# A change to a kernel

A Trainium2 kernel in raw Bass. Each change is traced through the code before it is run; then its result is given, and at the end why.

## The inputs

From the reference program:

~~~python
D_MODEL = 1024
BATCH = 1
SEQ = 1024
DEPTH = 1
DEC_BATCH = 1
DEC_SEQ = 32
PAST_LEN = 128
CHUNK = 64
Q_BLOCK = 128
RET_HEADS = 4
RET_DK = 128
RET_DV = 256
DA_HEADS = 4
DA_DK = 128
DA_DV = 256
D_FF = 2816
CONV_W = 3
PLE_DIM = 256
ROPE_THETA = 10000.0
EPS = 1e-6
RET_QK = RET_HEADS * RET_DK
RET_V = RET_HEADS * RET_DV
DA_QK = DA_HEADS * 2 * DA_DK
DA_V = DA_HEADS * DA_DV
IN_WIDTHS = (RET_QK, RET_QK, RET_V, RET_V, DA_QK, DA_QK, DA_V, D_MODEL, D_MODEL)
D_IN = sum(IN_WIDTHS)
SPLIT_IDX = [int(v) for v in np.cumsum(IN_WIDTHS)[:-1]]
kernel_name = 'hybrid_retention_diffattn_stream_step'
_drawn_inputs = setup_inputs
def setup_inputs(seed: int = 0) -> dict:
    key = jax.random.key(seed)
    ks = iter(jax.random.split(key, 32))
    def nrm(shape, scale):
        return jax.random.normal(next(ks), shape, jnp.float32) * scale
    def gain(shape):
        return 1.0 + nrm(shape, 0.02)
    return {
        'x_prompt': nrm((BATCH, SEQ, D_MODEL), 1.0),
        'x_sample': nrm((DEC_BATCH, DEC_SEQ, D_MODEL), 1.0),
        'cache_k': nrm((DEPTH, DEC_BATCH, PAST_LEN, DA_HEADS, 2, DA_DK), 1.0),
        'cache_v': nrm((DEPTH, DEC_BATCH, PAST_LEN, DA_HEADS, DA_DV), 1.0),
        'state_ret': nrm((DEPTH, DEC_BATCH, RET_HEADS, RET_DK, RET_DV), 0.3),
        'state_conv': nrm((DEPTH, DEC_BATCH, CONV_W - 1, 2 * D_FF), 1.0),
        'p_prompt': nrm((DEPTH, BATCH, SEQ, PLE_DIM), 1.0),
        'p_sample': nrm((DEPTH, DEC_BATCH, DEC_SEQ, PLE_DIM), 1.0),
        'g_mix': gain((DEPTH, D_MODEL)),
        'w_in': nrm((DEPTH, D_MODEL, D_IN), D_MODEL ** -0.5),
        'g_qn': gain((DEPTH, DA_DK)),
        'g_kn': gain((DEPTH, DA_DK)),
        'lam_q1': nrm((DEPTH, DA_DK), 0.1),
        'lam_k1': nrm((DEPTH, DA_DK), 0.1),
        'lam_q2': nrm((DEPTH, DA_DK), 0.1),
        'lam_k2': nrm((DEPTH, DA_DK), 0.1),
        'g_dnorm': gain((DEPTH, DA_DV)),
        'w_ret_br': nrm((DEPTH, RET_V, D_MODEL), RET_V ** -0.5),
        'w_da_br': nrm((DEPTH, DA_V, D_MODEL), DA_V ** -0.5),
        'w_out': nrm((DEPTH, D_MODEL, D_MODEL), D_MODEL ** -0.5),
        'g_ffn': gain((DEPTH, D_MODEL)),
        'w_up': nrm((DEPTH, D_MODEL, 2 * D_FF), D_MODEL ** -0.5),
        'conv_w': nrm((DEPTH, CONV_W, 2 * D_FF), CONV_W ** -0.5),
        'conv_b': nrm((DEPTH, 2 * D_FF), 0.02),
        'w_down': nrm((DEPTH, D_FF, D_MODEL), D_FF ** -0.5),
        'g_ple': gain((DEPTH, D_MODEL)),
        'w_ple_gate': nrm((DEPTH, D_MODEL, D_MODEL), D_MODEL ** -0.5),
        'w_ple': nrm((DEPTH, PLE_DIM, D_MODEL), PLE_DIM ** -0.5),
    }
def setup_inputs(seed=0):
    import zlib
    import numpy as np
    out = dict(_drawn_inputs(seed))
    spreads = {}
    factors = {'g_qn': 6.474, 'g_dnorm': 6.877, 'g_ffn': 2.92, 'conv_b': 4.584, 'g_ple': 8.0}
    for name, (base, spread) in spreads.items():
        noise = np.random.default_rng([zlib.crc32(name.encode()), seed]).standard_normal(out[name].shape)
        drawn = base * np.exp(spread * noise) if base else spread * noise
        out[name] = __import__('jax').numpy.asarray(drawn.astype(out[name].dtype))
    for name, factor in factors.items():
        out[name] = (out[name] * factor).astype(out[name].dtype)
    return out
~~~

## The kernel

This version passes the check below. Parts that the changes do not touch are left out, as marked.

~~~python
import math
from contextlib import ExitStack
import concourse.bass as bass
from concourse import mybir
F32 = mybir.dt.float32
F32R = mybir.dt.float32r
ALU = mybir.AluOpType
ACT = mybir.ActivationFunctionType
AX_X = mybir.AxisListType.X
P = 128
D = 1024
KT = D // P
NP = 1024
NS = 32
NT = NP + NS
PAST = 128
TILES = NP // P + 1
LAST = TILES - 1
THIRD = NT // 3
HEADS = 4
DK, DV = 128, 256
FF = 2816
FT = FF // P
GAP = 2
UW = NT + 2 * GAP
# ... lines 26 to 29 left out
SLOTS = 8
RAW = 4
C_RQ, C_RK, C_RV, C_RG, C_DQ, C_DK, C_DV, C_GA = 0, 512, 1024, 2048, 3072, 4096, 5120, 6144
GATES = 24
FIRST = 12
# ... lines 35 to 37 left out
U_UP = U_B + 24
U_DOWN = U_UP + 2 * FT
U_PLE = U_DOWN + 3 * 24
# ... lines 41 to 43 left out
A_PLE = A_UP + 2 * FT
# ... lines 45 to 51 left out
PRE_B1, PRE_FFN, PRE_PLE = TILES, TILES + 8, TILES + 32
USED_B1, USED_B2, USED_UP = 0, 7, 14
PG_SLOTS = (6, 7, 3)
# ... lines 55 to 57 left out
def rows(i):
    return P if i < LAST else NS
def kernel_program(nc, t):
    with ExitStack() as ctx:
# ... lines 62 to 67 left out
        w_raw = sb("w_raw", [P, RAW, 8 * P])
        w_hi = sb("w_hi", [P, SLOTS, 8 * P], F32R)
        w_lo = sb("w_lo", [P, SLOTS, 8 * P], F32R)
# ... lines 71 to 74 left out
        full = sb("full", [P, KT * NT])
        scr = sb("scr", [P, 6 * UW])
        ident = sb("ident", [P, P])
# ... lines 78 to 84 left out
        ps = ctx.enter_context(nc.psum_tensor("ps", [P, 8, 512], F32))
# ... lines 86 to 89 left out
        def ahi(k):
            return a_hi[:, k * NT:(k + 1) * NT]
# ... lines 92 to 97 left out
        def row(j, n=NT):
            return scr[:, j * UW:j * UW + n]
# ... lines 100 to 124 left out
        k_t_at = f.at
        k_t = f.take(2 * (NT + PAST)).rearrange("p (m n) -> p m n", m=2)
# ... lines 127 to 139 left out
        hc = full[:, 1536 + 2368 + 2560 + 512:1536 + 2368 + 2560 + 512 + HC]
        kd = k_t[:, 0, 0:3 * P].rearrange("p (b n) -> p b n", b=3)
        s_m = k_t[:, 0, 384:640].rearrange("p (b n) -> p b n", b=2)
        qk_t = k_t[:, 1, 0:512].rearrange("p (b n) -> p b n", b=2)
        q_d = k_t[:, 1, 512:768].rearrange("p (b n) -> p b n", b=2)
        gate_row = scr[:, 512 + 2 * 512 + 1024:512 + 2 * 512 + 1024 + NT]
        s_p, s_s = e0[:, 0:DV], e0[:, DV:2 * DV]
        names = """const_in gain_in vec_in xt_st gain_tr gain_ev vec_tr vec_ev lam_m lam_s lam_e lam_d
            x_tr x_ev_a x_ev_d xs_done xr_done xi_done xn_done xn_tr tail_x gate_part gate_ev gate_sig a_used hid_used sq_done ssq_done ssq_bc rms_rt rms_inv g_scaled
            w_begun tail_begun pre_done hi_done lo_done w_hi_done w_split acc_done acc_free
            head_const head_in ret_proj rope_m rope_done kd_done v_done qk_tr qk_ev qd_done
            sc_done sm_done o_done kv_done state_done o_sq o_rt o_inv o_nrm ot_tr ot_ev s_out
            d_in dc_tr dc_ev pa_done pb_done d_sq d_rt d_inv d_nrm d_ropem d_rope d_v d_tr d_ev
            s0_done s1_done m0_done m1_done e0_done e1_done r_inv r_lam t_done a_done
            at0_tr at1_tr at0_ev at1_ev pv_done do_sq do_rt do_inv do_nrm dot_tr dot_ev v_st
            x_add u_pad u_free conv_t silu_done hid_done hid_st u_last_done
            down_done down_free ul_tr ul_ev ul_st ple_in ple_tr ple_hi ple_lo
            sig_done y_mul y_done y_tr y_ev"""
        S = {n: sem(n) for n in names.split()}
        part_st = [sem(f"part_st{j}") for j in range(2)]
        w_landed = [sem(f"w_landed{j}") for j in range(RAW)]
# ... lines 161 to 175 left out
            return (rope_b, nrm)[n % 2][:, 0:THIRD]
        def wait_piece(eng, h, n, whole, part):
            if n % 3 == 2:
                eng.wait_ge(whole, h * 2 + (A_DIFF + n // 3 + 1))
# ... lines 180 to 186 stand in the diff
            return HID_GROUPS[g], HID_GROUPS[g + 1]
        def load_hidden(eng, g, third):
            k0, k1 = hid_group(g)
            eng.dma_start(a_pre[:, k0 * THIRD:k1 * THIRD].rearrange("p (k c) -> p k c", c=THIRD),
                          hid_d[k0:k1, :, bass.ds(third * THIRD, THIRD)].rearrange("k p n -> p k n")
                          ).then_inc(hid_in[g], 16)
        ple_in = scr[:, 2 * UW:2 * UW + TILES * 2 * P].rearrange("p (i c) -> p i c", i=TILES)
        ple_hi = w_hi[:, 0:3, :].rearrange("p s c -> p (s c)")[:, 0:2 * NT]
        ple_lo = w_lo[:, 0:3, :].rearrange("p s c -> p (s c)")[:, 0:2 * NT]
# ... lines 196 to 198 left out
        def ple_part(v, b):
            n = 2 * P if b < 4 else NS
            return v.rearrange("p (k n) -> p k n", k=2)[:, :, 2 * b * P:2 * b * P + n]
        def ple_block(b):
            n = 2 * P if b < 4 else NS
            return ps[:, 6 + b % 2, :].rearrange("p (k n) -> p k n", k=2)[:, :, 0:n]
# ... lines 205 to 207 left out
        def _(sp):
            def load_x(i):
# ... lines 210 to 212 left out
                src = t["x_prompt"][0, i * P:(i + 1) * P, :] if i < LAST else t["x_sample"][0]
                sp.dma_start(xin[0:rows(i), i % 3, :], src).then_inc(x_landed[i % 3], 16)
            def weights(before, j, src, wait=True):
                if wait:
                    sp.wait_ge(S["w_split"], before + (j - 3))
                dst = w_raw[:, j % RAW, 0:src.shape[1] * src.shape[2]]
                sp.dma_start(dst.rearrange("p (k c) -> p k c", k=src.shape[1]), src).then_inc(w_landed[j % RAW], 16)
            load_x(0)
            sp.dma_start(ident[:, :], t["c_ident"]).then_inc(S["const_in"], 16)
            for at, n, name in ((0, 8, "g_mix"), (8, 8, "g_ffn"), (16, 8, "g_ple"), (24, 2, "g_dnorm")):
                sp.dma_start(vecs[at:at + n, 0, :], t[name][0].rearrange("(r c) -> r c", c=P)).then_inc(S["gain_in"], 16)
# ... lines 224 to 242 left out
            for h in range(HEADS):
                at = (C_RQ + h * DK, C_RK + h * DK, C_RV + h * DV, C_RV + h * DV + P, gate_column(FIRST + h))
# ... lines 245 to 259 left out
            def down_weights(before, j, at):
                k = 8 * (j % 3)
                weights(before, j, w_of["w_down"][:, k:min(k + 8, FT), bass.ds(at + (j // 3) * P, P)])
            for j in range(6):
                down_weights(U_DOWN, j, 0)
            for g in range(4):
                sp.wait_ge(S["a_used"], USED_UP + -(-hid_group(g)[1] * THIRD // NT))
                sp.wait_ge(S["hid_st"], 32 * (hid_group(g)[1] + 1))
                load_hidden(sp, g, 0)
            for j in range(6, 12):
                down_weights(U_DOWN, j, 0)
            for j in range(12):
                down_weights(U_DOWN + 12, j, 4 * P)
            with sp.Fori(1, 3) as third:
                with sp.Fori(0, 2) as g:
                    for j in range(12):
                        down_weights(third * 24 + g * 12 + U_DOWN, j, g * (4 * P))
            for j in range(2):
                weights(U_PLE, j, w_of["w_ple"][:, :, j * 512:(j + 1) * 512])
            for j in range(8):
                weights(U_PG - 2, j + 2, w_of["w_ple_gate"][:, :, j * P:(j + 1) * P])
        @block.gpsimd
        def _(pool):
            def split(before, j, slot, words=8 * P):
                landed = (before + (j - j % RAW)) * 4 + 16
                pool.wait_ge(w_landed[j % RAW], landed)
                pool.sem_inc(S["w_begun"], 1)
                raw, hi, lo = w_raw[:, j % RAW, 0:words], w_hi[:, slot, 0:words], w_lo[:, slot, 0:words]
                pool.tensor_scalar(hi, raw, 1.0, 0.0, ALU.mult, ALU.add).then_inc(S["w_hi_done"], 1)
                pool.wait_ge(S["w_hi_done"], before + (j + 1))
                pool.tensor_tensor(lo, raw, hi.bitcast(F32), ALU.subtract).then_inc(S["w_split"], 1)
            for j in range(8):
                split(0, j, j)
            for j in range(8, FIRST):
                pool.wait_ge(S["acc_done"], j - 7)
                split(0, j, j - 8)
            for h in range(HEADS):
                for j in range(4):
                    if h:
                        pool.wait_ge(S["ret_proj"], h * TILES)
                    else:
                        pool.wait_ge(S["acc_done"], 4 + j + 1)
                    split(0, U_RET + 5 * h + j, 4 + j)
                pool.wait_ge(S["acc_done"], FIRST + h)
                split(0, U_RET + 5 * h + 4, RET_GATE_SLOT)
            def diff_units(before, gates_done):
                for j in range(6):
                    split(before, j, j)
                pool.wait_ge(S["acc_done"], gates_done)
                for j in range(6, 8):
                    split(before, j, j)
            for j in range(6):
                if j == 3:
                    pool.wait_ge(S["acc_done"], A_DIFF)
                if j == 4:
                    pool.wait_ge(S["ret_proj"], HEADS * TILES)
                split(U_DIFF, j, j)
            for j in range(6, 8):
                split(U_DIFF, j, j)
            with pool.Fori(1, HEADS) as h:
                pool.wait_ge(S["pb_done"], h * TILES)
                diff_units(h * 8 + U_DIFF, h * 2 + A_DIFF)
            pool.wait_ge(S["pb_done"], HEADS * TILES)
            for j in range(8):
                if j == 6:
                    pool.wait_ge(S["acc_done"], GATES)
                split(U_B, j, j)
            with pool.Fori(1, (U_DOWN - U_B) // 8) as g:
                for j in range(8):
                    pool.wait_ge(S["acc_done"], g * 8 + (A_B1 + j - 7))
                    split(g * 8 + U_B, j, j)
# ... lines 331 to 346 stand in the diff
            for m in range(8):
                if m >= 3:
                    pool.wait_ge(S["acc_done"], A_PLE + 2 * (m - 3) + 2)
                split(U_PLE, 2 + m, PG_SLOTS[m % 3])
        @block.tensor
        def _(pe):
            def three(out, lhs, rhs, start, stop):
                pe.matmul(out, lhs[0], rhs[0], start=start, stop=False)
                pe.matmul(out, lhs[0], rhs[1], start=False, stop=False)
                return pe.matmul(out, lhs[1], rhs[0], start=False, stop=stop)
            def bank_piece(n, slot, k, c):
                at = slice(k * NT + c * THIRD, k * NT + (c + 1) * THIRD)
                return three(acc(n)[:, c, :], (wk(w_hi, slot, k), wk(w_lo, slot, k)),
                             (a_hi[:, at], a_lo[:, at]), k == 0, k == KT - 1)
            def feature_tile(n, slot, release=False):
                for k in range(KT):
                    for c in range(3):
                        last = bank_piece(n, slot, k, c)
# ... lines 365 to 367 left out
            def first_pair(n, slot, ready, by_thirds):
                if by_thirds:
                    for c in range(3):
                        for m in range(2):
                            for k in range(KT):
                                if m == 0:
                                    pe.wait_ge(S["lo_done"], ready + c * KT + k + 1)
                                last = bank_piece(n + m, slot + m, k, c)
                            if c == 2:
                                last.then_inc(S["acc_done"], 1)
                else:
                    for k in range(KT):
                        pe.wait_ge(S["lo_done"], ready + k + 1)
                        for m in range(2):
                            for c in range(3):
                                last = bank_piece(n + m, slot + m, k, c)
                            if k == KT - 1:
                                last.then_inc(S["acc_done"], 1)
            pe.wait_ge(S["const_in"], 16)
            pe.wait_ge(S["gain_in"], 16 * 4)
            pe.transpose(ps[:, 7, 0:26], vecs[0:26, 0, :], ident[0:26, 0:26]).then_inc(S["gain_tr"], 1)
# ... lines 389 to 393 left out
            def first_gate_third(c, tiles):
                pe.wait_ge(S["w_split"], 1)
                pe.wait_ge(S["lo_done"], tiles)
# ... lines 397 to 399 left out
            for step in range(TILES + 1):
# ... lines 401 to 408 left out
                if i >= 0:
                    pe.wait_ge(S["xn_done"], i + 1)
                    if i >= 1:
                        pe.wait_ge(S["pre_done"], i)
# ... lines 413 to 436 left out
                feature_tile(j, j % SLOTS).then_inc(S["acc_done"], 1)
            pe.wait_ge(S["acc_free"], FIRST)
            def gate_third(bank, slot, c):
                for k in range(KT):
                    at = slice(k * NT + c * THIRD, k * NT + (c + 1) * THIRD)
# ... lines 442 to 455 left out
                    pe.sem_inc(S["tail_begun"], 1)
# ... lines 457 to 527 left out
            with pe.Fori(0, HEADS) as h:
# ... lines 529 to 541 left out
                for step in range(DIFF_STEPS):
                    def scores(m, i):
                        keys, first = (P * (i + 1), 0) if i < LAST else (NS + PAST, NP)
# ... lines 545 to 660 left out
                pe.wait_ge(S["acc_free"], h * 2 + (A_DIFF + 2))
                pe.wait_ge(S["gate_ev"], h * 4 + (2 * HEADS + 4))
            for b in range(3):
                n, u = A_B1 + 8 * b, U_B + 8 * b
                pe.wait_ge(S["w_split"], u + 2)
                pe.wait_ge(S["acc_free"], n)
                first_pair(0, 0, L_B1 + 8 * b, False)
                for j in range(2, 8):
                    pe.wait_ge(S["w_split"], u + j + 1)
                    pe.wait_ge(S["acc_free"], n + j - 1)
                    feature_tile(j, j, release=j == 7 and b < 2).then_inc(S["acc_done"], 1)
            pe.wait_ge(S["acc_free"], A_UP - 1)
            for c in range(3):
                sum_over_features(0, c, 6 + c + 1)
            pe.wait_ge(S["w_split"], U_UP + 2)
            pe.wait_ge(S["rms_rt"], 3)
            pe.wait_ge(S["acc_free"], A_UP)
            first_pair(0, 0, L_FFN, True)
            for j in range(2, 8):
                pe.wait_ge(S["w_split"], U_UP + j + 1)
                pe.wait_ge(S["acc_free"], A_UP + j - 1)
                feature_tile(j, j).then_inc(S["acc_done"], 1)
            with pe.Fori(1, 2 * FT // 8) as g:
                for j in range(8):
                    pe.wait_ge(S["w_split"], g * 8 + (U_UP + j + 1))
                    pe.wait_ge(S["acc_free"], g * 8 + (A_UP + j - 1))
                    feature_tile(j, j).then_inc(S["acc_done"], 1)
            for j in range(2 * FT - 4, 2 * FT):
                pe.wait_ge(S["w_split"], U_UP + j + 1)
                pe.wait_ge(S["acc_free"], A_UP + j - 1)
                feature_tile(j, j % SLOTS, release=j == 2 * FT - 1).then_inc(S["acc_done"], 1)
            def down_piece(m, k):
                slot = (U_DOWN + 3 * m + k // 8) % SLOTS
                at = slice(k * THIRD, (k + 1) * THIRD)
                return three(ps[:, (m + 6) % 8, 0:THIRD], (wk(w_hi, slot, k % 8), wk(w_lo, slot, k % 8)),
                             (a_hi[:, at], a_lo[:, at]), k == 0, k == FT - 1)
            with pe.Fori(0, 3) as third:
                pe.wait_ge(S["down_free"], third * 8 + 2)
                for k in range(FT):
                    if k % 8 == 0:
                        pe.wait_ge(S["w_split"], third * 24 + (U_DOWN + 3 + k // 8 + 1))
                    pe.wait_ge(S["lo_done"], third * FT + (L_DOWN + k + 1))
                    for m in range(2):
                        last = down_piece(m, k)
                        if k == FT - 1:
                            last.then_inc(S["down_done"], 1)
                pe.wait_ge(S["acc_free"], A_PLE)
                for m in range(2, 8):
                    pe.wait_ge(S["down_free"], third * 8 + (m + 1))
                    for k in range(FT):
                        if k % 8 == 0:
                            pe.wait_ge(S["w_split"], third * 24 + (U_DOWN + 3 * m + k // 8 + 1))
# ... lines 713 to 715 left out
                    last.then_inc(S["down_done"], 1)
            def out_rows(m):
                pe.wait_ge(S["y_done"], m + 1)
                for part, (i0, i1) in enumerate(((0, 4), (4, 8), (8, 9))):
                    need = 3 * m + (0, 0, 1)[part]
                    if need:
                        pe.wait_ge(S["y_ev"], need)
                    for i in range(i0, i1):
                        r = rows(i)
# ... lines 725 to 730 stand in the diff
                last = pe.transpose(ps[0:4 * FT, 0, b * P:(b + 1) * P], flat, ident[:, :])
            last.then_inc(S["ul_tr"], 1)
            pe.wait_ge(S["down_free"], 8 * 3 + 7)
            sum_over_features(1, 0, SSQ_DOWN + 7)
# ... lines 735 to 751 stand in the diff
                if m:
                    pe.wait_ge(S["sig_done"], m)
                    feature_tile(1, PG_SLOTS[m % 3]).then_inc(S["acc_done"], 1)
                else:
                    pe.wait_ge(S["rms_rt"], 6)
                    for c in range(3):
                        for k in range(KT):
                            pe.wait_ge(S["lo_done"], L_PLE + c * KT + k + 1)
                            last = bank_piece(1, PG_SLOTS[0], k, c)
                    last.then_inc(S["acc_done"], 1)
            def ple_product(m):
                if m == 0:
                    pe.wait_ge(S["w_split"], U_PLE + 2)
# ... lines 765 to 767 left out
                for k in range(2):
                    at = k * 512 + (m % 4) * P
                    for c in range(3):
                        cut = slice(k * NT + c * THIRD, k * NT + (c + 1) * THIRD)
                        last = three(acc(0)[:, c, :],
                                     (w_hi[:, 4 + m // 4, at:at + P], w_lo[:, 4 + m // 4, at:at + P]),
                                     (ple_hi[:, cut], ple_lo[:, cut]), k == 0, k == 1)
                last.then_inc(S["acc_done"], 1)
# ... lines 776 to 783 left out
        def _(act):
            full_k = full[:, :].rearrange("p (k n) -> p k n", k=KT)
            for step in range(TILES + 2):
# ... lines 787 to 805 left out
                if i >= 0:
                    r = rows(i)
                    act.wait_ge(S["pre_done"], i + 1)
                    act.activation(a_hi_k[:, :, i * P:i * P + r], a_pre_k[:, :, i * P:i * P + r],
                                   ACT.Copy).then_inc(S["hi_done"], 1)
# ... lines 811 to 844 left out
            act.wait_ge(S["lo_done"], TILES)
# ... lines 846 to 850 left out
            def root(i, sq, rt, dim, n, before, done):
                r = rows(i)
                act.wait_ge(sq, before)
                act.activation(st[0:r, rt:rt + n], st[0:r, dim[0]:dim[0] + n], ACT.Sqrt, bias=eps[0:r, 0:1],
                               scale=1.0 / dim[1]).then_inc(done, 1)
            with act.Fori(0, HEADS) as h:
# ... lines 857 to 859 left out
                for step in range(TILES + 4):
# ... lines 861 to 875 left out
                    if 0 <= i < TILES:
# ... lines 877 to 886 left out
                        act.activation(o_n[0:r, b, :], ps[0:r, 6, 0:DV], ACT.Copy,
# ... lines 888 to 902 left out
                act.wait_ge(S["acc_free"], h + (FIRST + 1))
                act.dma_start(gates_d[bass.ds(h + FIRST, 1)].rearrange("k p n -> p (k n)"), gate_row).then_inc(gate_st[0], 16)
                act.wait_ge(gate_st[0], h * 16 + (FIRST // 2 * 16 + 16))
                act.wait_ge(S["s_out"], h * 32 + 32)
                act.wait_ge(ot_st[0], h * (16 * 5) + 16 * 5)
                act.wait_ge(ot_st[1], h * (16 * 4) + 16 * 4)
            def load_side(q, src):
# ... lines 910 to 915 stand in the diff
                act.dma_start(v_tok[:, TILES, :], t["cache_v"][0, 0][:, bass.ds(h, 1)].rearrange("t h d -> t (h d)")).then_inc(S["d_in"], 16)
                for step in range(DIFF_STEPS):
                    if final and step == TILES + 2:
                        act.wait_ge(S["s1_done"], HEADS * TILES)
                        for q in range(2):
                            load_side(q, b1_source(q))
# ... lines 922 to 930 left out
                    if 0 <= i < TILES:
# ... lines 932 to 935 left out
                        for m in range(4):
                            if m == 3:
                                act.wait_ge(S["pb_done"], c9 + (i + 1))
                            bank, at = (2 * b, m * P) if m < 3 else (2 * b + 1, 0)
# ... lines 940 to 948 left out
                    if 0 <= i < TILES:
# ... lines 950 to 956 left out
                        act.dma_start(out[:, bass.ds(h, 1)].rearrange("t h d -> t (h d)"), v_tok[0:r, i, :]).then_inc(S["v_st"], 16)
# ... lines 958 to 995 left out
                                       accum_out=st[0:r, 29 + 2 * b:30 + 2 * b]).then_inc(S["e1_done"], 1)
                    for n in (2 * (step - TILES - 1), 2 * (step - TILES - 1) + 1):
                        if 0 <= n < 6:
                            wait_piece(act, h, n, S["acc_free"], S["gate_ev"])
# ... lines 1000 to 1008 stand in the diff
                for sems in (k_st, dot_st):
                    act.wait_ge(sems[0], h * (16 * 5) + 16 * 5)
                    act.wait_ge(sems[1], h * (16 * 4) + 16 * 4)
# ... lines 1012 to 1023 stand in the diff
                act.activation(side(q), side(q), ACT.Sigmoid).then_inc(S["gate_sig"], 1)
            for m in range(3):
                load_side(16 + m, gates_d[8 + m])
            for m in range(3):
                sigmoid_of(16 + m)
            for m in range(3, 8):
                act.wait_ge(S["acc_free"], A_B1 + m - 2)
                load_side(16 + m, gates_d[8 + m])
                if m >= 4:
                    sigmoid_of(16 + m - 1)
            def reused(k, used, done):
                if k < KT - 1:
                    act.wait_ge(S["a_used"], used + k + 1)
                else:
                    act.wait_ge(S["acc_done"], done)
            def load_branch_b(k):
                act.wait_ge(S["acc_free"], A_B1 + 6 + k)
                load_side(24 + k, o_d[8 + k])
# ... lines 1042 to 1044 left out
            for k in range(KT):
# ... lines 1046 to 1049 left out
                act.activation(ahi(k), side(24 + k), ACT.Copy).then_inc(S["hi_done"], 1)
                act.wait_ge(S["lo_done"], L_B2 + k + 1)
# ... lines 1052 to 1055 left out
            for m in range(3, 8):
                act.wait_ge(S["acc_free"], A_B2 + m - 2)
# ... lines 1058 to 1060 left out
            def load_residual(m):
                act.wait_ge(S["acc_free"], A_B2 + 6 + m)
# ... lines 1063 to 1066 left out
            for k in range(KT):
# ... lines 1068 to 1071 left out
                act.activation(ahi(k), x(k), ACT.Copy).then_inc(S["hi_done"], 1)
            for m in range(7):
                act.wait_ge(S["acc_free"], A_OUT + m + 1)
                if m >= 2:
                    act.wait_ge(S["ssq_done"], m - 1)
                act.activation(row(1) if m else row(0), x(m), ACT.Square).then_inc(S["sq_done"], 1)
                if m < 5:
                    load_side(43 + m, xt_d[3 + m])
            for c in range(3):
                if c < 2:
                    act.wait_ge(S["tail_x"], c + 1)
                else:
                    act.wait_ge(S["acc_free"], A_UP)
                act.wait_ge(S["ssq_done"], 6)
                act.activation(third_of(row(1), c), third_of(x(7), c), ACT.Square).then_inc(S["sq_done"], 1)
            roots_of_means(0, 0)
            hi_of_scaled(PRE_FFN)
            def conv_input(u, n, before, free):
                act.wait_ge(S["acc_done"], before)
                act.wait_ge(S["u_free"], free)
                src = acc(n)
                act.copy(u[:, GAP:GAP + 2 * THIRD].rearrange("p (c n) -> p c n", c=2), src[:, 0:2, :])
                act.copy(u[:, GAP + 2 * THIRD:GAP + NP], src[:, 2, 0:NP - 2 * THIRD])
                act.copy(u[:, 2 * GAP + NP:UW], src[:, 2, NP - 2 * THIRD:THIRD]).then_inc(S["acc_free"], 1)
            def silu_of(j):
                act.wait_ge(S["u_free"], j * 2 + 3)
                act.activation(row(1, CW), row(1, CW), ACT.Silu).then_inc(S["silu_done"], 1)
            def store_hidden(j):
                act.wait_ge(S["hid_done"], j + 2)
                out = hid_d[bass.ds(j, 1)].rearrange("k p n -> p (k n)")
                act.dma_start(out[:, 0:NP], row(5, NP)).then_inc(S["hid_st"], 16)
                act.dma_start(out[:, NP:NT], row(5, CW)[:, NP + GAP:CW]).then_inc(S["hid_st"], 16)
            def hi_of_hidden(g, third):
                act.wait_ge(hid_in[g], third * 16 + 16)
                for k in range(*hid_group(g)):
                    cut = slice(k * THIRD, (k + 1) * THIRD)
                    act.activation(a_hi[:, cut], a_pre[:, cut], ACT.Copy).then_inc(S["hi_done"], 1)
# ... lines 1109 to 1113 left out
            conv_input(u_g, 0, A_PLE - 1, FT * 2 - 1)
            silu_of(FT - 1)
            conv_input(u_v, 1, A_PLE, FT * 2)
            act.wait_ge(S["acc_done"], A_PLE)
# ... lines 1118 to 1125 left out
            act.dma_start(ple_in[:, 0:LAST, :], t["p_prompt"][0, 0].rearrange("(i p) c -> p i c", p=P)).then_inc(S["ple_in"], 16)
            act.dma_start(ple_in[0:NS, LAST, :], t["p_sample"][0, 0]).then_inc(S["ple_in"], 16)
            def square_of_third(third, m):
                act.wait_ge(S["down_free"], third * 8 + (9 + m))
                cut = bass.ds(third * THIRD, THIRD)
                if m >= 2:
# ... lines 1132 to 1140 stand in the diff
                            act.wait_ge(S["hid_used"], third * (FT - 1) + hid_group(g)[1])
                        else:
                            act.wait_ge(S["down_done"], third * 8 + 8)
                        load_hidden(act, g, third + 1)
# ... lines 1145 to 1163 stand in the diff
                    act.wait_ge(S["acc_done"], A_PLE + (2 * m + 1 if m else 2))
                    if m:
                        act.wait_ge(S["y_mul"], m)
                    act.activation(thirds(row(0)), acc(1), ACT.Sigmoid).then_inc(S["sig_done"], 1)
# ... lines 1168 to 1186 left out
        def _(dve):
# ... lines 1188 to 1194 left out
            for step in range(TILES + 3):
# ... lines 1196 to 1207 left out
                if 0 <= i < TILES:
                    r = rows(i)
                    dve.wait_ge(S["xn_tr"], i + 1)
                    dve.tensor_tensor(a_pre_k[:, :, i * P:i * P + r],
                                      ps[:, 5:7, :].rearrange("p b (k c) -> p (b k) c", k=4)[:, :, 0:r],
                                      cols[:, 0:KT].unsqueeze(2).broadcast_to([P, KT, r]), ALU.mult).then_inc(S["pre_done"], 1)
                i = step - 3
                if 0 <= i < TILES:
                    r = rows(i)
                    at = slice(i * P, i * P + r)
                    dve.wait_ge(S["hi_done"], i + 1)
                    dve.tensor_tensor(a_lo_k[:, :, at], a_pre_k[:, :, at], a_hi_k[:, :, at].bitcast(F32),
                                      ALU.subtract).then_inc(S["lo_done"], 1)
# ... lines 1221 to 1228 left out
            dve.scalar_tensor_tensor(lam, lamt[:, 6:7], LAM_INIT, lamt[:, 7:8], ALU.add, ALU.subtract).then_inc(S["lam_d"], 1)
# ... lines 1230 to 1236 left out
                dve.tensor_tensor(alo(k), src, ahi(k).bitcast(F32), ALU.subtract).then_inc(S["lo_done"], 1)
# ... lines 1238 to 1284 left out
                        dve.tensor_copy(third_of(gate_row, c), ps[:, c, 0:THIRD]).then_inc(S["acc_free" if c == 2 else "gate_ev"], 1)
# ... lines 1286 to 1331 left out
            with dve.Fori(0, HEADS) as h:
                c9 = h * TILES
                for step in range(DIFF_STEPS):
# ... lines 1335 to 1341 left out
                            dve.tensor_copy(gate_piece(n), ps[:, (3 + n) % 4, 0:THIRD]).then_inc(S["acc_free" if n % 3 == 2 else "gate_ev"], 1)
# ... lines 1343 to 1367 left out
                    if 0 <= i < TILES:
# ... lines 1369 to 1372 left out
                        for m in range(4):
                            bank, at = (2 * b, m * P) if m < 3 else (2 * b + 1, 0)
# ... lines 1375 to 1430 left out
                    dve.tensor_tensor(row(2 - k % 2), side(2 * k), side(2 * k + 1), ALU.mult).then_inc(S["pre_done"], 1)
# ... lines 1432 to 1440 left out
                dve.tensor_tensor(thirds(x(m)), acc(m), thirds(side(q)), ALU.mult).then_inc(S["acc_free"], 1)
# ... lines 1442 to 1456 left out
                dve.tensor_tensor(thirds(row(1 + m % 2)), acc(m), thirds(side(q)), ALU.mult).then_inc(S["acc_free"], 1)
# ... lines 1458 to 1462 left out
            for m in range(9):
# ... lines 1464 to 1468 left out
                    dve.tensor_tensor(thirds(x(m)), acc(m), thirds(side(q)), ALU.add).then_inc(S["acc_free"], 1)
                elif m == 7:
                    for c in range(3):
                        last = dve.tensor_tensor(third_of(x(7), c), acc(7)[:, c, :], third_of(side(q), c), ALU.add)
                        last.then_inc(S["tail_x" if c < 2 else "acc_free"], 1)
# ... lines 1474 to 1478 left out
            dve.wait_ge(S["acc_free"], A_UP)
            dve.wait_ge(S["lo_done"], L_DOWN)
            dve.memset(u_g[:, 0:GAP], 0.0).then_inc(S["u_free"], 1)
            dve.memset(u_v[:, 0:GAP], 0.0).then_inc(S["u_free"], 1)
            dve.memset(row(5, 2), 0.0).then_inc(S["hid_done"], 1)
            dve.wait_ge(S["hid_done"], 1)
            dve.memset(row(5, 2), 0.0).then_inc(S["hid_st"], 32)
            def conv(j, half):
# ... lines 1487 to 1491 left out
                dve.wait_ge(S["acc_free"], j * 2 + (A_UP + half + 1))
                at = (3 + half) * UW + NP
# ... lines 1494 to 1503 left out
            def hidden(j):
# ... lines 1505 to 1507 left out
                dve.tensor_tensor(row(5, CW), row(1, CW), row(2, CW), ALU.mult).then_inc(S["hid_done"], 1)
            def lo_of_hidden(g, third):
                for k in range(*hid_group(g)):
                    cut = slice(k * THIRD, (k + 1) * THIRD)
                    dve.wait_ge(S["hi_done"], third * FT + (L_DOWN + k + 1))
                    dve.tensor_tensor(a_lo[:, cut], a_pre[:, cut], a_hi[:, cut].bitcast(F32),
                                      ALU.subtract).then_inc(S["lo_done"], 1)
# ... lines 1515 to 1523 left out
            def down_sum(third, m):
                cut = bass.ds(third * THIRD, THIRD)
                dve.wait_ge(S["down_done"], third * 8 + (m + 1))
                dve.tensor_tensor(x(m)[:, cut], x(m)[:, cut], ps[:, (m + 6) % 8, 0:THIRD], ALU.add).then_inc(S["down_free"], 1)
            def down_squares(third, m):
                add_squares(row(0)[:, bass.ds(third * THIRD, THIRD)], row(1, THIRD),
                            third * 8 + (10 + m + 1), third * 7 + (SSQ_DOWN + m - 1))
            def down_third(third, following):
# ... lines 1532 to 1534 left out
                        down_squares(third, m - 1)
                down_squares(third, 6)
                if following:
                    for g in range(5):
# ... lines 1539 to 1553 stand in the diff
                dve.wait_ge(S["acc_done"], A_PLE + 2 * m + 2)
                if m:
                    dve.wait_ge(S["y_done"], m)
                dve.tensor_tensor(thirds(row(1)), acc(0), thirds(row(0)), ALU.mult).then_inc(S["y_mul"], 1)
                dve.wait_ge(S["y_mul"], m + 1)
                dve.tensor_tensor(x(m), x(m), row(1), ALU.add).then_inc(S["y_done"], 1)
# ... lines 1560 to 1562 left out
OUTPUTS = [("y_prompt", (1, NP, D)), ("y_sample", (1, NS, D)),
           ("new_k_prompt", (1, 1, NP, HEADS, 2, DK)), ("new_k_sample", (1, 1, NS, HEADS, 2, DK)),
           ("new_v_prompt", (1, 1, NP, HEADS, DV)), ("new_v_sample", (1, 1, NS, HEADS, DV)),
           ("ret_prompt", (1, 1, HEADS, DK, DV)), ("ret_sample", (1, 1, HEADS, DK, DV)),
           ("conv_prompt", (1, 1, 2, 2 * FF)), ("conv_sample", (1, 1, 2, 2 * FF))]
def shape_constants():
# ... lines 1569 to 1573 left out
    ret = np.zeros((HEADS, P, HC))
    for h in range(HEADS):
# ... lines 1576 to 1601 left out
~~~

## The check

Each version is built for the chip and then run in the instruction-level simulator with its race detector on. The run must end, and the outputs must be finite and agree with the reference within bounds. A version can fail by a data race, a semaphore race, a deadlock, NaN or inf, wrong values, a read of memory that it has not written, or a refusal by the build. The simulator fills memory that was never written with NaN and refuses most reads of bytes that still belong to an earlier tile. The race detector takes semaphore waits and drains, with what follows from them, as order. Queue order serves between TensorE's matmuls and transposes, except in the row-tile case below; on another engine it does not order a compute instruction's write after an earlier compute instruction's read, whatever the distance. It also counts as data races, when nothing orders them, two engines on one PSUM bank and 32-partition quadrant, reads included; two matmuls from different row tiles of one tiling mode into one bank and quadrant; and two Pool instructions in which different Q7 cores both read or both write the same 16 partitions, the cores being counted from each operand's start partition. A wait on an engine's compute instruction covers its earlier compute instructions. Most reads of SBUF or PSUM bytes last written under another tensor's name are refused, padding included.

## Change 1, to the kernel above

~~~diff
--- before.py
+++ after.py
@@ -180,7 +180,9 @@
             else:
                 eng.wait_ge(part, h * 4 + (2 * HEADS + 2 * (n // 3) + n % 3 + 1))
         def side(q):
-            return row(3 + q % 3) if q >= 2 else full[:, k_t_at + q * NT:k_t_at + (q + 1) * NT]
+            return row(3 + q % 3) if q >= 4 else full[:, k_t_at + q * NT:k_t_at + (q + 1) * NT]
+        def down_words(j):
+            return 8 * P if j % 3 < 2 else (FT - 16) * P
         def third_of(v, c):
             return v[:, c * THIRD:(c + 1) * THIRD]
         def hid_group(g):
@@ -331,16 +333,19 @@
             for j in range(U_DOWN - 4, U_DOWN):
                 pool.wait_ge(S["acc_done"], j - U_B + A_B1 - 7)
                 split(0, j, j % SLOTS)
-            def down_units(before, tiles, first):
+            for j in range(8):
+                pool.wait_ge(S["acc_done"], A_PLE - 7 + j)
+                split(U_DOWN, j, (U_DOWN + j) % SLOTS, words=down_words(j))
+            def down_lo(before, j):
+                slot, words = (U_DOWN + j) % SLOTS, down_words(j)
+                pool.wait_ge(S["w_hi_done"], before + (j + 1))
+                pool.tensor_tensor(w_lo[:, slot, 0:words], w_raw[:, j % RAW, 0:words],
+                                   w_hi[:, slot, 0:words].bitcast(F32), ALU.subtract).then_inc(S["w_split"], 1)
+            for j in range(8, 24):
+                down_lo(U_DOWN, j)
+            with pool.Fori(1, 3) as third:
                 for j in range(24):
-                    if first and j < 8:
-                        pool.wait_ge(S["acc_done"], A_PLE - 7 + j)
-                    else:
-                        pool.wait_ge(S["down_done"], tiles + ((j - 8) // 3 + 1))
-                    split(before, j, (U_DOWN + j) % SLOTS, words=8 * P if j % 3 < 2 else (FT - 16) * P)
-            down_units(U_DOWN, 0, True)
-            with pool.Fori(1, 3) as third:
-                down_units(third * 24 + U_DOWN, third * 8, False)
+                    down_lo(third * 24 + U_DOWN, j)
             for j in range(2):
                 pool.wait_ge(S["down_done"], 24)
                 split(U_PLE, j, 4 + j)
@@ -725,6 +730,17 @@
                         last = pe.transpose(ps[0:r, 6 + part % 2, (i % 4) * P:(i % 4 + 1) * P],
                                             x(m)[:, i * P:i * P + r], ident[:, :])
                     last.then_inc(S["y_tr"], 1)
+            def ple_transposes(b):
+                for i in range(2 * b, min(2 * b + 2, TILES)):
+                    r = rows(i)
+                    for k in range(2):
+                        at = (2 * k + i % 2) * P
+                        last = pe.transpose(ps[:, 6 + b % 2, at:at + r], ple_in[0:r, i, k * P:(k + 1) * P],
+                                            ident[0:r, 0:r])
+                last.then_inc(S["ple_tr"], 1)
+            pe.wait_ge(S["ple_in"], 32)
+            ple_transposes(0)
+            ple_transposes(1)
             pe.wait_ge(S["down_free"], 8 * 3 + 6)
             for b in range(2):
                 flat = u_last[:, b * FT:(b + 1) * FT, :].rearrange("p j w -> p (j w)")
@@ -735,17 +751,9 @@
             pe.wait_ge(S["down_free"], 8 * 4)
             sum_over_features(1, 1, SSQ_DOWN + 14)
             sum_over_features(1, 2, SSQ_DOWN + 21)
-            pe.wait_ge(S["ple_in"], 32)
-            for b in range(5):
-                if b >= 2:
-                    pe.wait_ge(S["ple_lo"], b - 1)
-                for i in range(2 * b, min(2 * b + 2, TILES)):
-                    r = rows(i)
-                    for k in range(2):
-                        at = (2 * k + i % 2) * P
-                        last = pe.transpose(ps[:, 6 + b % 2, at:at + r], ple_in[0:r, i, k * P:(k + 1) * P],
-                                            ident[0:r, 0:r])
-                last.then_inc(S["ple_tr"], 1)
+            for b in range(2, 5):
+                pe.wait_ge(S["ple_lo"], b - 1)
+                ple_transposes(b)
             pe.wait_ge(S["ple_lo"], 5)
             def gate_product(m):
                 pe.wait_ge(S["w_split"], U_PG + m + 1)
@@ -910,6 +918,9 @@
                 act.dma_start(side(q), src).then_inc(side_in[q % 3], 16)
             def b1_source(q):
                 return o_d[q // 2] if q % 2 == 0 else gates_d[q // 2]
+            def branch_a_hi(k):
+                act.wait_ge(S["pre_done"], PRE_B1 + k + 1)
+                act.activation(ahi(k), row(2 - k % 2), ACT.Copy).then_inc(S["hi_done"], 1)
             def diff_head(h, final):
                 c9 = h * TILES
                 act.dma_start(kc, t["cache_k"][0, 0][:, bass.ds(h, 1)].rearrange("t h m d -> t (h m d)")).then_inc(S["d_in"], 16)
@@ -1000,9 +1011,13 @@
                             out = gates_d[bass.ds(h * 2 + (A_DIFF + n // 3), 1), :, n % 3 * THIRD:(n % 3 + 1) * THIRD]
                             act.dma_start(out.rearrange("k p n -> p (k n)"), gate_piece(n)).then_inc(part_st[n % 2], 16)
                     if final and step == TILES + 3:
-                        load_side(3, b1_source(3))
+                        act.wait_ge(S["v_st"], HEADS * (16 * TILES))
+                        for q in range(2, 4):
+                            load_side(q, b1_source(q))
                 if final:
                     load_side(4, b1_source(4))
+                    act.wait_ge(S["acc_done"], GATES)
+                    branch_a_hi(0)
                 act.wait_ge(part_st[0], h * 48 + 48)
                 act.wait_ge(part_st[1], h * 48 + 48)
                 act.wait_ge(S["v_st"], h * (16 * TILES) + 16 * TILES)
@@ -1012,12 +1027,12 @@
             with act.Fori(0, HEADS - 1) as h:
                 diff_head(h, False)
             diff_head(HEADS - 1, True)
-            load_side(2, b1_source(2))
+            load_side(5, b1_source(5))
             for k in range(KT):
-                act.wait_ge(S["pre_done"], PRE_B1 + k + 1)
-                act.activation(ahi(k), row(2 - k % 2), ACT.Copy).then_inc(S["hi_done"], 1)
-                for q in (2 * k + 3, 2 * k + 4):
-                    if 4 < q < 16:
+                if k:
+                    branch_a_hi(k)
+                for q in (2 * k + 2, 2 * k + 3):
+                    if 5 < q < 16:
                         load_side(q, b1_source(q))
             def sigmoid_of(q):
                 act.wait_ge(side_in[q % 3], 16 * (q // 3 + 1))
@@ -1132,9 +1147,18 @@
                     act.wait_ge(S["ssq_done"], third * 7 + (SSQ_DOWN + m - 1))
                 act.activation(row(1, THIRD) if m else row(0)[:, cut], x(m)[:, cut],
                                ACT.Square).then_inc(S["sq_done"], 1)
+            def weights_hi(third, m, following):
+                for j in range(3 * m + 8, 3 * m + 11):
+                    if j < 24 or following:
+                        slot, words = (U_DOWN + j) % SLOTS, down_words(j)
+                        act.wait_ge(S["down_done"], third * 8 + (m + 1))
+                        act.wait_ge(w_landed[j % RAW], (third * 24 + (U_DOWN + j - j % RAW)) * 4 + 16)
+                        act.activation(w_hi[:, slot, 0:words], w_raw[:, j % RAW, 0:words],
+                                       ACT.Copy).then_inc(S["w_hi_done"], 1)
             def down_third(third, following):
                 for m in range(7):
                     square_of_third(third, m)
+                    weights_hi(third, m, following)
                 if following:
                     for g in range(5):
                         if g < 4:
@@ -1145,19 +1169,24 @@
                         if g:
                             hi_of_hidden(g - 1, third + 1)
                     hi_of_hidden(4, third + 1)
+                    weights_hi(third, 7, following)
                 square_of_third(third, 7)
             with act.Fori(0, 2) as third:
                 down_third(third, True)
             down_third(2, False)
+            def ple_hi_part(b):
+                act.wait_ge(S["down_done"], 24)
+                act.wait_ge(S["ple_tr"], b + 1)
+                act.activation(ple_part(ple_hi, b), ple_block(b), ACT.Copy).then_inc(S["ple_hi"], 1)
+            for b in range(2):
+                ple_hi_part(b)
             act.wait_ge(S["ul_ev"], 1)
             for w in range(4):
                 out = t["conv_prompt" if w < 2 else "conv_sample"][0, 0, w % 2].rearrange("(b j c) -> j b c", b=2, c=P)
                 act.dma_start(out, ul_rows[w:4 * FT:4, :].rearrange("p (b c) -> p b c", b=2)).then_inc(S["ul_st"], 16)
             roots_of_means(1, 3)
-            for b in range(5):
-                act.wait_ge(S["ple_tr"], b + 1)
-                src, dst = ple_block(b), ple_part(ple_hi, b)
-                act.activation(dst, src, ACT.Copy).then_inc(S["ple_hi"], 1)
+            for b in range(2, 5):
+                ple_hi_part(b)
             hi_of_scaled(PRE_PLE)
             for m in range(9):
                 if m < 8:
@@ -1539,15 +1568,19 @@
                         lo_of_hidden(g, third + 1)
                 down_sum(third, 7)
                 down_squares(third, 7)
+            def ple_lo_part(b):
+                dve.wait_ge(S["ple_hi"], b + 1)
+                dve.tensor_tensor(ple_part(ple_lo, b), ple_block(b), ple_part(ple_hi, b).bitcast(F32),
+                                  ALU.subtract).then_inc(S["ple_lo"], 1)
             with dve.Fori(0, 2) as third:
                 down_third(third, True)
             down_third(2, False)
+            for b in range(2):
+                ple_lo_part(b)
             dve.wait_ge(S["ul_tr"], 1)
             dve.tensor_copy(ul_rows[0:4 * FT, :], ps[0:4 * FT, 0, 0:2 * P]).then_inc(S["ul_ev"], 1)
-            for b in range(5):
-                dve.wait_ge(S["ple_hi"], b + 1)
-                dve.tensor_tensor(ple_part(ple_lo, b), ple_block(b), ple_part(ple_hi, b).bitcast(F32),
-                                  ALU.subtract).then_inc(S["ple_lo"], 1)
+            for b in range(2, 5):
+                ple_lo_part(b)
             norm_and_split(16, L_PLE, 3)
             for m in range(8):
                 dve.wait_ge(S["sig_done"], m + 1)
~~~

### Trace

1. Hunks, in order.
   - `side(q)`: q = 2, 3 move from scratch rows to `full` at `k_t_at + q*NT`. `down_words` is new.
   - Pool: down units 0..7 keep `split`. Units 8..71 become `down_lo`, which only writes `w_lo` and waits `w_hi_done`.
   - PE: `ple_transposes(0)` and `(1)`, banks 6 and 7, move ahead of the `down_free` waits.
   - ACT: `branch_a_hi` is factored out and k = 0 runs inside the final head. Side loads are reordered to 0, 1, 2, 3, 4, 5.
   - ACT: `weights_hi` writes `w_hi` and increments `w_hi_done`. Ple hi parts 0, 1 move earlier.
   - DVE: ple lo parts 0, 1 move earlier.

2. Side slots. `k_t` holds 2*(1024+32+128) = 2368 words, and q = 2, 3 cover words 2112..4223 from `k_t_at`, so they run past it into what follows (the size 2560 suggests `v_tok`). The new line `act.wait_ge(S["v_st"], HEADS * (16 * TILES))` covers the stores. Whether the last PV matmuls read those bytes later lies in left-out lines; not judged.

3. Side loads in the k loop. After `branch_a_hi(k)` come q = 2k+2 and 2k+3.
   - k = 0 and k = 1 load nothing (2..5 are already issued).
   - k = 2 loads 6 (row 3) and 7 (row 4). Row 4's q = 4 was consumed by product 2, covered by `pre_done` PRE_B1+3.
   - k = 3 loads 8 (row 5, after q = 5 in product 2) and 9 (row 3, after q = 6 in product 3).
   - k = 6 loads 14 and 15, and k = 7 loads nothing. Each residue gets its loads in rising q, which matches `16 * (q // 3 + 1)`.

4. `branch_a_hi(0)` overwrites `ahi(0)`, which the gate matmuls read. `act.wait_ge(S["acc_done"], GATES)` stands before it. DVE's product 0 needs sides 0 and 1, loaded at step TILES+2, so no cycle shows in the printed lines.

5. Weight slot reuse. `weights_hi(third, m)` writes units 3m+8..3m+10 over units 3m..3m+2, which tile m reads, and waits `down_done` third*8+m+1. For m = 0 units 8, 9, 10 replace 0, 1, 2; for m = 5 unit 23 replaces 15; for m = 7 units 29, 30, 31 replace 21, 22, 23. Pool writes `w_lo` of the same slot only after `w_hi_done`, so it inherits that order. `w_raw` is refilled after `w_split`, which follows the lo, which follows the hi; both readers are covered.

6. Could this cycle? PE tile 2 needs units up to 8, from ACT m = 0, after tile 0. Tile 3 needs unit 11, from ACT m = 1. Tile 7 needs unit 23, from ACT m = 5, which waits `down_free` third*8+14, six sums. In the next third the first pair needs unit 29, from `weights_hi(third, 7, following)`, placed before `square_of_third(third, 7)` and needing `down_done` third*8+8. Loading unit j needs unit j-4 split, always already obtainable. No deadlock.

7. Early ple transposes. Tiles 0 and 1 of the last third use banks (0+6)%8 = 6 and 7, read by `down_sum`. PE's own `down_free` waits in third 2 stop at 24, which covers only third 1, as counts begin at 8. Does anything order `down_sum(2, 0)` and `(2, 1)` before the transposes? Tile 7 waits `w_split` for unit 23. That follows pool's lo, then ACT's hi at m = 5, which comes after `square_of_third(2, 5)` with `down_free` 16+14 = 30. Six sums are therefore done, and banks 6 and 7 are free. The banks of `sum_over_features(1, ...)` are left out.

8. Early ple hi and lo write slots 0 and 1 of `w_hi` and `w_lo`. `act.wait_ge(S["down_done"], 24)` stands before the write, and lo follows `ple_hi`. Pool's PLE units use slots 4, 5, 6, 7, 3 and are disjoint.

9. `w_hi_done` now has two incrementing engines. Pool increments for everything up to U_DOWN+7 and waits in `split`: `pool.wait_ge(S["w_hi_done"], before + (j + 1))`, so U_DOWN+7 at j = 6 and U_DOWN+8 at j = 7. ACT increments for unit 8 onward. Is ACT's first increment ordered after pool's hi of unit 7?
   - ACT at third 0, m = 0 waits `down_free` 9, so `down_sum(0, 0)`, so `down_done` 1.
   - PE reaches that after the first pair, whose waits are `w_split >= U_DOWN + 3 + k//8 + 1`, at most U_DOWN+6. That is units 0..5 only.
   - ACT also waits `w_landed[0]` for unit 8. SP issued that load after `w_split >= U_DOWN + 5`, units 0..4. Unit 9 needs U_DOWN+6 and unit 10 needs U_DOWN+7.
   
   No printed wait makes ACT's hi of units 8 and 9 follow pool's units 6 and 7.

10. Consequence. Suppose pool has done hi of 0..6, giving U_DOWN+7, and issued hi of 7. ACT's increment for unit 8 raises the semaphore to U_DOWN+8. Pool's wait at j = 7 passes without its own hi having landed, and `lo` may subtract stale `w_hi` bytes. The wait at j = 6 can likewise be met by an ACT increment. Real timing probably lets pool finish first, since PE's first pair runs 22 k-steps, but order is judged by waits. Pool's acc_done waits in the down splits, at most A_PLE, order pool behind PE and not ACT behind pool. ACT lines 1109 to 1125 are partly left out; the printed ones hold no wait on `w_split`.

11. The other handover. Pool's PLE splits increment `w_hi_done` after `down_lo` of unit 71 waited U_DOWN+72, which includes all ACT increments. That side is ordered. Inside ACT's range only ACT increments, in order, so those pool waits are sound once the handover itself is ordered.

12. Legality. ACT Copy from fp32 SBUF to an F32R slot has the form already used for `a_hi`; Pool's subtract stays in SBUF.

13. Weighing. Buffers, banks and progress hold as printed, with a residual doubt on the side 2, 3 bytes. The fault is the handover of `w_hi_done` from Pool to ACT around units 6..9 of the first down third: two engines' increments can meet the same Pool wait, independent of values. The forecast is a semaphore race.

Verdict before the run: it fails with a semaphore race (chance of passing: 22 in 100).

### Result

The version failed with a semaphore race.

~~~text
SemaphoreRace: Activation (I-10582) increments semaphore 137:w_hi_done from 140 to 141 and is not ordered after Pool (I-1165)'s wait for it >= 139, which can be met by Pool (I-1163) (incremented it to 139) and also by this update: on hardware the wait may pass after either.
~~~

## Trying a fix

Steps 9 and 10 found this. The 140 to 141 update is Activation's `weights_hi` for unit 8; the wait for 139 is likely Pool's at j = 6. Activation must first wait until Pool has split unit 7, which one `w_split` wait before the thirds supplies.

~~~diff
--- before.py
+++ after.py
@@ -1172,4 +1172,5 @@
                     weights_hi(third, 7, following)
                 square_of_third(third, 7)
+            act.wait_ge(S["w_split"], U_DOWN + 8)
             with act.Fori(0, 2) as third:
                 down_third(third, True)
~~~

Pool's subtract for unit 7 follows its own waits at j = 6 and j = 7, so every Activation increment now comes after both. Units 6 and 7 need only the up projection, SP's loads and earlier splits, all obtainable before Activation enters its down loop, so no cycle shows. The remaining risk is a hidden fault: sides 2 and 3 over bytes that matmuls in left-out lines may still read, or the early transposes' banks. Passing looks more likely than not. Chance of passing: 69 in 100.

The patched version passed the check.

The run confirms that `act.wait_ge(S["w_split"], U_DOWN + 8)` closes the reported race and that no second fault shows in the check; the patched version was not run on a chip. It cures the fault and keeps the move to Activation. It adds one wait: Activation's first square of the down phase now also comes after Pool's split of unit 7. The try's "must first wait until Pool has split unit 7" is stricter than the rule: a wait by Activation for `w_hi_done` at `U_DOWN + 8` would order its increments after the Pool increments that both waits count. That form was not run. The risks in left-out lines were guesses.

## Why change 1 failed

For a wait for at least a count, an increment which that wait does not count, and which is ordered neither after the wait it could meet nor after the increments which that wait counts, is a semaphore race. Before the change Pool alone incremented `w_hi_done`, so its own order placed each later increment after each earlier wait. The patched version gets that order across the handover from `w_split`, which only Pool's subtracts raise.

Chip harm is unclear: an early pass lets Pool subtract before its own `hi` has landed, but both operations use the same partitions per core. The Trainium skill's GPSIMD page requires a wait where an instruction reads partitions that a different core wrote.

The trace in hindsight. Steps 9 and 10 decided it, and both hold. Step 10 took unit 7's wait as its main example and noted that the wait at j = 6 "can likewise be met". Step 10's "Real timing probably lets pool finish first" is a guess, not run. Step 2 (side 2 and 3 bytes) and step 7 (banks of `sum_over_features`) rested on left-out lines; the patched version keeps both and passed the same check.

To carry over. When part of the work that increments a counted semaphore moves to another engine, check that, for every older wait it could meet, the new engine's first increment is ordered after that wait or after the increments which that wait counts. Otherwise give it a semaphore of its own.
